# A change to a kernel

A Trainium2 kernel in raw Bass. Each change is traced through the code before it is run; then its result is given, and at the end why.

## The inputs

From the reference program:

~~~python
D_MODEL = 1024
BATCH = 1
SEQ = 256
DEPTH = 2
GRID_W = 64
CTX_LEN = 256
QBLK = 128
ROPE_THETA = 10000.0
EPS = 1e-6
NEG = -1e30
DH = 64
N_BRANCH = 4
BR_WIDTH = 8 * DH
H_A = 8
Q_LORA = 256
KV_LORA = 128
NOPE_A = 64
ROPE_A = 32
V_A = 64
H_B = 8
KV_B = 2
WINDOW = 128
H_C = 8
KH_MAX = 8
KW = 16
H_D = 8
KV_D = 2
D_FF = 256 * (-(-8 * D_MODEL // (3 * 256)))
MOD_CHUNKS = 6
IN_SPLITS = (
    ('a_cq', Q_LORA), ('a_ckv', KV_LORA), ('a_kr', ROPE_A),
    ('b_q', H_B * DH), ('b_k', KV_B * DH), ('b_v', KV_B * DH),
    ('c_q', H_C * DH), ('c_k', H_C * DH), ('c_v', H_C * DH),
    ('d_q', H_D * DH), ('d_k', KV_D * DH), ('d_v', KV_D * DH),
    ('gate', N_BRANCH * D_MODEL),
)
IN_COLS = sum(w for _, w in IN_SPLITS)
kernel_name = 'hybrid_gated_mixer_dit'
_drawn_inputs = setup_inputs
def setup_inputs(seed: int = 0) -> dict:
    key = jax.random.key(seed)
    ks = jax.random.split(key, 23)
    f32 = jnp.float32
    def nrm(k, shape, std):
        return jax.random.normal(k, shape, f32) * std
    def gain(k, n):
        return 1.0 + 0.05 * jax.random.normal(k, (DEPTH, n), f32)
    L = DEPTH
    return {
        'x': nrm(ks[0], (BATCH, SEQ, D_MODEL), 1.0),
        'c': nrm(ks[1], (BATCH, D_MODEL), 1.0),
        'ctx': nrm(ks[2], (BATCH, CTX_LEN, D_MODEL), 1.0),
        'c_ctx': nrm(ks[3], (D_MODEL,), 1.0),
        'w_mod': nrm(ks[4], (L, D_MODEL, MOD_CHUNKS * D_MODEL), 0.5 * D_MODEL ** -0.5),
        'b_mod': nrm(ks[5], (L, MOD_CHUNKS * D_MODEL), 0.02),
        'g_pre_mix': gain(ks[6], D_MODEL),
        'g_post_mix': gain(ks[7], D_MODEL),
        'g_pre_ffn': gain(ks[8], D_MODEL),
        'g_post_ffn': gain(ks[9], D_MODEL),
        'w_in': nrm(ks[10], (L, D_MODEL, IN_COLS), D_MODEL ** -0.5),
        'g_a_q': gain(ks[11], Q_LORA),
        'g_a_kv': gain(ks[12], KV_LORA),
        'w_a_uq': nrm(ks[13], (L, Q_LORA, H_A * (NOPE_A + ROPE_A)), Q_LORA ** -0.5),
        'w_a_ukv': nrm(ks[14], (L, KV_LORA, H_A * (NOPE_A + V_A)), KV_LORA ** -0.5),
        'sink_b': nrm(ks[15], (L, H_B), 0.5),
        'rpb_c': nrm(ks[16], (L, H_C, 2 * KH_MAX - 1, 2 * KW - 1), 0.2),
        'g_d_q': gain(ks[17], DH),
        'g_d_k': gain(ks[18], DH),
        'w_branch': nrm(ks[19], (L, N_BRANCH, BR_WIDTH, D_MODEL), BR_WIDTH ** -0.5),
        'w_out': nrm(ks[20], (L, D_MODEL, D_MODEL), D_MODEL ** -0.5),
        'w_ffn_in': nrm(ks[21], (L, D_MODEL, 2 * D_FF), D_MODEL ** -0.5),
        'w_ffn_out': nrm(ks[22], (L, D_FF, D_MODEL), D_FF ** -0.5),
    }
def setup_inputs(seed=0):
    import zlib
    import numpy as np
    out = dict(_drawn_inputs(seed))
    spreads = {}
    factors = {'g_pre_mix': 3.043,
     'g_post_ffn': 2.845,
     'g_a_q': 8.0,
     'g_a_kv': 4.893,
     'sink_b': 64.0,
     'rpb_c': 6.678,
     'g_d_q': 8.0,
     'g_d_k': 8.0}
    for name, (base, spread) in spreads.items():
        noise = np.random.default_rng([zlib.crc32(name.encode()), seed]).standard_normal(out[name].shape)
        drawn = base * np.exp(spread * noise) if base else spread * noise
        out[name] = jnp.asarray(drawn.astype(out[name].dtype))
    for name, factor in factors.items():
        out[name] = (out[name] * factor).astype(out[name].dtype)
    return out
~~~

## The kernel

This version passes the check below. Parts that the changes do not touch are left out, as marked.

~~~python
from contextlib import ExitStack
import math
import numpy as np
import concourse.bass as bass
from concourse import mybir
ALU = mybir.AluOpType
ACT = mybir.ActivationFunctionType
F32 = mybir.dt.float32
F32R = mybir.dt.float32r
AX_X = mybir.AxisListType.X
P = 128
DEPTH, D, SEQ, CTX, DFF, DH = 2, 1024, 256, 256, 2816, 64
NTOK = SEQ + CTX
KT = D // P
# ... lines 15 to 18 left out
QL, KVL, NOPE, ROPE = 256, 128, 64, 32
DA = NOPE + ROPE
WIDTHS = (('a_cq', QL), ('a_ckv', KVL), ('a_kr', ROPE), ('b_q', 512), ('b_k', 128), ('b_v', 128),
          ('c_q', 512), ('c_k', 512), ('c_v', 512), ('d_q', 512), ('d_k', 128), ('d_v', 128), ('gate', 4 * D))
OFF = {}
for _n, _w in WIDTHS:
    OFF[_n] = sum(w for _, w in WIDTHS[:len(OFF)])
# ... lines 26 to 35 left out
SET_PLACES = {('A', 9): (0, 0, 0, 0, 0, .45, .5, .5, .7), ('B', 7): (0, .1, .2, .35, .35, .6, .7),
              ('B', 20): (-.3, -.3, -.3, -.3, -.3, 0, 0, 0, 0, 0, 0, .34, .34, .4, .4, .4, .67, .67, .67, .67),
              ('D', 9): (0, .1, .2, .3, .3, .45, .55, .75, .8),
              ('D', 24): (-.2, -.2, -.2, -.2, -.2, 0, 0, 0, 0, 0, 0, .17, .17, .34, .34, .4, .4, .5, .51, .51, .76, .76, .76, .84)}
AT_START = (3, 4)
GATES = ((((0, AT_START[0], KT), (1, 0, 4)), ((1, 4, KT),), ((2, 0, KT),), ((3, 0, KT),)),
         (((0, AT_START[1], KT), (1, 0, KT)), ((2, 0, KT),), (), ((3, 0, KT),)))
AHEAD = 4
HALF = D // 2
WARM = 26
MOD_COLS = 256
MOD0 = 16 * P
# ... lines 48 to 55 stand in the diff
NFIRST, NKEPT, NCONST = CONST['power'][1], CONST['halves'][1], CONST['maskB'][1]
O_HI, O_LO, Q_AT, K_AT, V_AT, PT_AT = 0, 8192, 16384, 18432, 20480, 22528
ARENA = PT_AT + 4096
M_HI, M_LO = Q_AT, Q_AT + KT * NTOK
SUMS_AT = M_LO + KT * NTOK
H_HI, H_LO = 0, FT * NTOK
# ... lines 62 to 67 left out
RINGS = {'acc': 3, 'raw': 3, 'rawk': 1, 'tmp': 2, 'fil': 2, 'gate0': 14, 'gate': 8, 'gate2': 8, 'Q': 2, 'K': 2, 'V': 2, 'S': 2, 'P': 2, 'Pn': 2, 'T': 1,
         'PT': 2, 'pv': 1, 'w': W_RING, 'load': L_RING, 'merge': 1, 'spare': 1, 'b3': 1, 'b4': 1, 'bias': 2, 'tab': 2, 'small': 2, 'mod': 2, 'mod1': 4, 'modf': 1}
SIGNALS = {
# ... lines 71 to 74 left out
    'modw': ('mod_first', 'mod_acc'), 'modsum': ('mod_sum',), 'modadd': ('mod_ready',), 'coef': ('coef_ready',),
    'xsq': ('x_squares',), 'mstat': ('stat_mean', 'stat_rstd'), 'un0': ('x_normed',),
    'ym': ('piece_used',), 'ym_a': (), 'ym_b': ('piece_used',), 'yend': ('y_done',), 'warm': (),
    'ysq': ('ysq_done',), 'yg': ('y_scaled',), 'ystat': ('y_mean', 'y_rstd'),
    'ysum': ('y_first',), 'hn': ('h_new',), 'hsq': ('hsq_done',), 'hsum': ('h_first',), 'hstat': ('h_mean', 'h_rstd'),
    'un_a': ('un_left',), 'un_b': ('un_right',), 'ut': ('u_turned',), 'rowput': (), 'rowget': (),
# ... lines 81 to 88 stand in the diff
    'tr': ('p_turned',), 'trs': ('pt_hi', 'pt_lo'), 'pv': ('pv_done',), 'ov': ('o_hi', 'o_lo'),
    'gsig': ('gate_tanh',), 'gmul': ('gate_mul',), 'gacc': ('gate_acc',), 'ms': ('m_hi', 'm_lo'),
    'fsig': ('ffn_sig', 'ffn_silu'), 'fh': ('ffn_h', 'hid_hi', 'hid_lo'),
}
class ModPlan:
# ... lines 94 to 102 left out
    def rest(self, l):
        while self.late or self.todo and self.todo[0][1][0] <= l:
            self.some(1) if l == 0 else self.point(2)
        self.p.mods_done.append([key for kind, key, _ in self.p.steps if kind == 'modw'][-1])
# ... lines 107 to 135 left out
    def point(self, us):
# ... lines 137 to 141 left out
        while self.todo and self.todo[0][1][0] == self.layer:
# ... lines 143 to 150 left out
            else:
                self.late.append((key, 2))
class Plan:
    def __init__(self):
        self.steps, self.tile = [], {}
        self.slot, self.freed, self.users = {}, {}, {r: [] for r in RINGS}
# ... lines 157 to 160 left out
    def step(self, kind, key, **facts):
        self.steps.append((kind, key, facts))
        self.made.update((name, key) for name in SIGNALS[kind])
    def ready(self, ring):
        users, n = self.users[ring], RINGS[ring]
        return len(users) < n or self.made.issuperset(users[-n])
    def take(self, ring, key, *frees):
        users = self.users[ring]
        n = RINGS[ring]
        self.slot[ring, key] = len(users) % n
        self.freed[ring, key] = users[-n] if len(users) >= n else ()
        users.append(frees)
    def gemm(self, key, pieces, src, kt_of, rows, n, frees, need=(), ring='acc'):
# ... lines 174 to 189 left out
def build_plan():
    p = Plan()
    S = p.steps
# ... lines 193 to 202 left out
    def normed(key, l, which, side, cols, bank=None):
# ... lines 204 to 236 left out
        both = nts > 2
# ... lines 238 to 265 left out
        for i, (kind, side, kt) in enumerate(parts):
# ... lines 267 to 306 left out
    for l in range(DEPTH):
        last = l == DEPTH - 1
        nq = SEQ if last else NTOK
        ckv, kr, cq = (l, 'ckv'), (l, 'kr'), [(l, 'cq', 0), (l, 'cq', 1)]
        nm, first = (l, 'pre_mix'), ('first', l, 'mix')
        group(first, [(ckv, 'acc', [('rawsq_ready', ckv)], QL, P, NTOK), (cq[0], 'acc', [('rawsq_ready', cq[0])], 0, P, nq),
                      (cq[1], 'spare', [('rawsq_ready', cq[1])], P, P, nq),
                      (kr, 'merge', [('raw_ready', kr)], OFF['a_kr'] - NOPE, DA, NTOK)],
              [dict(w='w_in', l=l, row=kt, nk=1, cols=OFF['b_q'], starts=[0]) for kt in range(KT)],
              nm)
        if l == 0:
            for kt in range(KT + 1):
                if kt < KT and kt != 4:
                    normed((nm, 0, kt), 0, 0, None, NTOK)
                if kt:
# ... lines 322 to 325 left out
                    if kt == 4:
                        first_columns(1)
                        normed((nm, 0, kt), 0, 0, None, NTOK)
# ... lines 329 to 332 left out
        def proj(name, key, n, c0=0, cols=P, halves=None, frees=(), need=None):
            return p.gemm(key, win_pieces(l, name, c0, cols, halves), 'U', lambda j: range(4 * j, 4 * j + 4), cols, n,
                          frees, need or {})
        units = [('A', h, [h]) for h in range(8)] + [('B', j, [j, j + 4]) for j in range(4)] \
            + [('C', j, [2 * j, 2 * j + 1]) for j in range(4)] + [('D', j, [j, j + 4]) for j in range(4)]
        kgen, items, of_unit, first_head = {}, [], [], {}
        for b, j, heads in units:
# ... lines 340 to 345 left out
            of_unit.append(mine)
        last_item = {}
        for it in items:
# ... lines 349 to 352 left out
        TURN = 4 * 256
        def pieces_then(make, cost, count=2):
            steps = []
            def first():
                steps.extend(halved(make()))
                S.append(steps.pop(0))
            return [(cost / 2, first)] + [(cost / 2, lambda: S.append(steps.pop(0)))] * (2 * count - 1)
        def chain(key, kind, n, make, ring, gen, free, rows=P, g=None):
            out = pieces_then(make, piece_cost(n, 2), 1) if kind == 'A' else pieces_then(make, piece_cost(n))
            def evac():
                p.take('raw', key, ('op_hi', key), ('op_lo', key))
                p.step('evac', key, rows=(0, rows), n=n)
                if kind == 'D':
                    p.take('fil', key, ('stat_sum', key))
                    p.step('evacsq', key, rows=(0, rows), n=n)
            def stat():
                p.take('acc', ('stat', key), ('stat_mean', key))
                p.step('stat', key, srcs=[key], nh=2, dim=DH, n=n)
            def gain():
                p.take('acc', ('bc', key), ('normed', key))
# ... lines 373 to 383 stand in the diff
            if kind != 'C':
                out.append((0, evac))
# ... lines 386 to 392 stand in the diff
            def evac():
                p.take('raw', key, ('v_turned', key))
                p.step('evac', key, rows=(P - wide, P), n=NTOK)
            def turn():
                p.take('acc', ('vtr', key), ('v_lo', key))
                p.step('vtr', key, wide=wide)
            def store():
                p.take('V', gen, free)
                p.step('vs', key, wide=wide, dst=gen)
            if make:
                out += pieces_then(make, piece_cost(NTOK))
            return out + [(0, evac), (TURN, turn), (0, store)]
        def projection(u):
# ... lines 406 to 410 left out
            if b == 'A':
                key, qkey = (l, 'A', 'kv', j), (l, 'A', 'q', j)
                def kv():
                    S.extend(p.gemm(key, [dict(w='ukv', l=l, h=j)], 'ckv', lambda _: range(1), P, NTOK,
                                    [('op_lo', key), ('raw_ready', key)], {0: [('op_lo', ckv)]}))
                def kstore():
                    p.take('K', gen, kfree)
                    p.step('qks', key, src='acc', rows=(0, NOPE), n=NTOK, dst=('K', gen))
                qs = chain(qkey, 'A', nq, lambda: p.gemm(
                    qkey, [dict(w='uq', l=l, h=j)], 'cq', lambda _: range(2), DA, nq, [('raw_ready', qkey)],
                    {0: [('op_lo', cq[1]), ('op_lo', cq[0])]}), 'Q', u, qfree, rows=DA)
                vs = v_chain(key, gen, vfree, DH)
                return [*qs[:3], (piece_cost(NTOK, 1), kv), vs[0], qs[3], (0, kstore), vs[1], qs[4], vs[2]]
# ... lines 424 to 426 left out
            done = 'op_lo' if b == 'C' else 'rawsq_ready' if b == 'D' else 'raw_ready'
# ... lines 428 to 434 left out
            vs = v_chain(vkey, gen, vfree, P, lambda: proj(low + '_v', vkey, NTOK, c0=own,
                                                           frees=[('raw_ready', vkey)]))
            if b == 'C':
                return vs[:5] + ks + qs + vs[5:]
            if b == 'B':
                return ks[:5] + qs[:4] + [ks[5], qs[4], qs[5], ks[6], qs[6]] + vs
            k_raw, k_sum, k_norm, k_rot, k_store = ks[4:]
            q_raw, q_sum, q_norm, q_rot, q_store = qs[4:]
            v_raw, v_turn, v_store = vs[4:]
            return ks[:4] + [k_raw, *qs[:2], k_sum, *qs[2:4], q_raw, k_norm, q_sum, q_norm, k_rot, k_store, q_rot, q_store] \
                + vs[:4] + [v_raw, v_turn, v_store]
# ... lines 446 to 519 left out
        class Filler:
# ... lines 521 to 525 left out
            def ready(self, owed):
# ... lines 527 to 532 left out
            def half(self):
# ... lines 534 to 576 left out
        def run_slot(k, micro, owed):
# ... lines 578 to 580 left out
            while micro or fill.ready(owed):
                more = fill.ready(owed) or fill.half()
# ... lines 583 to 618 left out
        def latent(k, n):
            p.take('raw', k, ('op_hi', k), ('op_lo', k))
            p.take('fil', k, ('stat_sum', ckv if k == ckv else cq[1]))
            p.step('evac', k, rows=(0, P), n=n)
            p.step('evacsq', k, rows=(0, P), n=n)
# ... lines 624 to 626 left out
        def latent_rstd(nm, n):
            p.take('acc', ('bc', nm), ('normed', nm))
            p.step('bcast', nm, n=n)
        def latent_store(k, nm, n, col, dst):
            p.step('gn', k, bc=nm, n=n, g=(l, col))
            p.step('qks', k, src='raw', rows=(0, P), n=n, dst=dst)
# ... lines 633 to 636 left out
        p.take('rawk', kr, ('op_hi', kr), ('op_lo', kr))
        p.step('evac', kr, rows=(0, DA), n=NTOK)
        latent_sum(ckv, [ckv], KVL, NTOK)
        latent(cq[0], nq)
        gate_piece()
        latent_rstd(ckv, NTOK)
        latent(cq[1], nq)
        latent_sum(cq[1], cq, QL, nq)
# ... lines 645 to 652 stand in the diff
            gate_piece()
            fill.flush()
# ... lines 655 to 661 stand in the diff
            gate_piece()
        fill.flush()
        for cost, micro in projection((l, 'A', 0)):
            if cost == TURN:
                gate_piece()
# ... lines 667 to 671 left out
        for un, mine in enumerate(of_unit):
            if un + 1 < len(units):
                u2 = (l, *units[un + 1][:2])
                micro = projection(u2)
                if len(micro) > 9 or u2[1] == 'A':
# ... lines 677 to 835 left out
    for kind, key, _ in S:
        if kind in ('mm', 'mm_a', 'gmm', 'gmm_a', 'ym', 'ym_a') and key not in p.used:
            p.used.add(key)
            use.append(key)
    for key in use:
# ... lines 841 to 862 left out
    at = {(kind, key): i for i, (kind, key, _) in enumerate(order)}
# ... lines 864 to 866 left out
        for i, key in enumerate(keys):
# ... lines 868 to 876 left out
def build(nc, x, c, ctx, c_ctx, w_mod, b_mod, g_pre_mix, g_post_mix, g_pre_ffn, g_post_ffn, w_in, g_a_q, g_a_kv,
          w_a_uq, w_a_ukv, sink_b, bias_rows, g_d_q, g_d_k, w_branch, w_out, w_ffn_in, w_ffn_out, consts, out):
    plan = build_plan()
    steps, tile = plan.steps, plan.tile
    weights = dict(w_in=w_in, w_mod=w_mod, w_branch=w_branch, w_out=w_out, w_ffn_in=w_ffn_in, w_ffn_out=w_ffn_out)
    count, total = {}, {}
    for kind, key, f in steps:
# ... lines 884 to 887 left out
    for what, key in plan.loads:
# ... lines 889 to 899 left out
    with ExitStack() as es:
        def sb(name, shape, dt=F32):
            return es.enter_context(nc.sbuf_tensor(name, shape, dt))
        sem = {name: es.enter_context(nc.semaphore(name)) for name in total}
# ... lines 904 to 938 left out
        tmp = sb("tmp", [P, 2, NTOK])
# ... lines 940 to 947 left out
        rows = flat[:, 0:DEPTH * P].rearrange("p (l c) -> p l c", l=DEPTH)
# ... lines 949 to 961 left out
        bank = [es.enter_context(nc.psum_tensor(f"bank{i}", [P, 512], F32)) for i in range(8)]
        def const(name, rows_=P):
            return C[0:rows_, CONST[name][0]:CONST[name][1]]
        ident = const('ident')
# ... lines 966 to 980 left out
                eng.wait_ge(sem['piece_used'], count['piece_used', (key, end)])
# ... lines 982 to 985 left out
        def acc(key):
            if ('spare', key) in plan.slot:
                return bank[5]
            return bank[6] if ('merge', key) in plan.slot else bank[plan.slot['acc', key]]
# ... lines 990 to 1000 left out
        def raw(key):
            if ('rawk', key) in plan.slot:
                return Y[:, BT_AT:BT_AT + NTOK]
            at = RAW_AT + plan.slot['raw', key] * NTOK
            return Y[:, at:at + NTOK]
# ... lines 1006 to 1021 left out
        def z(at, n=NTOK):
# ... lines 1023 to 1059 left out
        def split_places(eng, key, f):
# ... lines 1061 to 1064 left out
                eng.wait_ge(sem['piece_used'], count['piece_used', last_piece(key)])
                src = acc(key)[r0:r1, 0:n]
            else:
                ready = 'roped' if ('roped', key) in count else 'normed'
                eng.wait_ge(sem[ready], count[ready, key])
# ... lines 1070 to 1098 left out
        def _(sp):
# ... lines 1100 to 1109 left out
            for l in range(DEPTH):
                sp.dma_start(rows[0:48, l, :], b_mod[l].rearrange("(k p) -> k p", p=P)).then_inc(s_rows, 16)
# ... lines 1112 to 1114 left out
                sp.dma_start(rows[80:82, l, :], g_a_q[l].rearrange("(k p) -> k p", p=P)).then_inc(s_rows, 16)
                sp.dma_start(rows[82:83, l, :], g_a_kv[l:l + 1, :]).then_inc(s_rows, 16)
                for i, g in enumerate((g_d_q, g_d_k)):
                    for half in range(2):
                        sp.dma_start(rows[83 + i:84 + i, l, half * DH:(half + 1) * DH],
                                     g[l:l + 1, :]).then_inc(s_rows, 16)
                sp.dma_start(sink[:, l, :], sink_b[l:l + 1, :].to_broadcast([P, 8])).then_inc(s_rows, 16)
            for at, (what, key) in enumerate(plan.loads):
# ... lines 1123 to 1133 left out
                if what == 'mod':
                    (l, ch), j = key
                    for name, k_ in plan.freed['mod1' if l else 'mod', key]:
# ... lines 1137 to 1145 left out
                for name, k_ in plan.freed['load', key]:
# ... lines 1147 to 1150 left out
                if pc['w'] == 'uq':
                    h = pc['h']
                    sp.dma_start(dst.rearrange("p (k m) -> p k m", k=2),
                                 w_a_uq[l, :, h * DA:(h + 1) * DA].rearrange("(k p) m -> p k m", p=P)).then_inc(done, 16)
# ... lines 1155 to 1172 left out
        def _(pool):
            for kind, key, f in steps:
                if kind in ('stat', 'mstat'):
# ... lines 1176 to 1181 left out
                    pool.tensor_tensor(stat[:, 1, 0:m], stat[:, 0, 0:m], const('power')[:, 0:m],
                                       ALU.pow).then_inc(sem['stat_rstd'], 1)
                elif kind in ('ystat', 'hstat'):
                    a, tt = kind[0], key[1]
                    at = 0 if a == 'y' else 3
                    pool.wait_ge(sem[a + '_mean'], count[a + '_mean', key])
# ... lines 1188 to 1196 stand in the diff
                    pool.wait_ge(sem['bias_full'], count['bias_full', key])
                    pool.wait_ge(sem['bias_hi'], count['bias_hi', key])
                    pool.tensor_tensor(bias_r(u, i, 1), Y[:, BT_AT:BT_AT + 384], bias_r(u, i, 0).bitcast(F32),
                                       ALU.subtract).then_inc(sem['bias_lo'], 1)
                elif kind == 'den':
                    pool.wait_ge(sem['rec_ready'], count['rec_ready', key])
                    for name, k_ in plan.freed['Pn', key]:
# ... lines 1204 to 1206 left out
                    pool.tensor_tensor(prob('Pn', key).rearrange("p (m k) -> p m k", m=m),
                                       prob('P', key).rearrange("p (m k) -> p m k", m=m),
                                       small[:, plan.slot['small', key], 10:10 + m].unsqueeze(2).to_broadcast([P, m, w]),
                                       ALU.mult).then_inc(sem['prob_ready'], 1)
                elif kind == 'split' and key in plan.on_pool:
# ... lines 1212 to 1215 left out
                    for name, k_ in plan.freed['w', key]:
                        pool.wait_ge(sem[name], count[name, k_])
                    pool.tensor_tensor(w_ring[:, slot, 1, 0:sz], load_ring[:, plan.slot['load', key], 0:sz],
                                       w_ring[:, slot, 0, 0:sz].bitcast(F32), ALU.subtract).then_inc(sem['w_lo_pool'], 1)
                elif kind == 'gacc':
# ... lines 1221 to 1227 left out
                    pool.tensor_tensor(a, a, fil[:, plan.slot['fil', ('gate', key)], 0:f['n']],
                                       ALU.add).then_inc(sem['gate_acc'], 1)
# ... lines 1230 to 1237 left out
        def _(act):
            for kind, key, f in steps:
# ... lines 1240 to 1247 left out
                elif kind == 'init':
                    act.wait_ge(s_const, 32)
                    act.activation(ident_r[:, :], ident, ACT.Copy).then_inc(s_init, 1)
# ... lines 1251 to 1254 left out
                elif kind == 'split':
                    sz = piece_size(tile[key[0]]['pieces'][key[1]])
                    act.wait_ge(load_sem[landed[key][0]], landed[key][1])
                    for name, k_ in plan.freed['w', key]:
# ... lines 1259 to 1292 left out
                elif kind == 'rowget':
# ... lines 1294 to 1297 left out
                    for side in range(f['sides']):
                        act.dma_start(gain_rows[:, side, :],
                                      gain_kept[l, g, side:side + 1, :].to_broadcast([P, D])).then_inc(s_get[l][g], 16)
# ... lines 1301 to 1325 left out
                elif kind in ('evac', 'evacsq'):
                    r0, r1 = f['rows']
                    n = f['n']
                    act.wait_ge(sem['piece_used'], count['piece_used', last_piece(key)])
                    src = acc(key)[r0:r1, 0:n]
                    if kind == 'evac':
                        for name, k_ in plan.freed.get(('raw', key), ()):
                            act.wait_ge(sem[name], count[name, k_])
                        act.activation(raw(key)[r0:r1, 0:n], src, ACT.Copy).then_inc(sem['raw_ready'], 1)
                    else:
                        for name, k_ in plan.freed['fil', key]:
                            act.wait_ge(sem[name], count[name, k_])
                        act.activation(fil[r0:r1, plan.slot['fil', key], 0:n], src,
                                       ACT.Square).then_inc(sem['rawsq_ready'], 1)
                elif kind == 'qks':
                    for d in split_places(act, key, f):
                        ins = act.activation(d[0], d[2], ACT.Copy)
                    ins.then_inc(sem['op_hi'], 1)
                elif kind == 'vs':
                    act.wait_ge(sem['v_turned'], count['v_turned', key])
# ... lines 1346 to 1348 left out
                    act.activation(dst, src, ACT.Copy).then_inc(sem['v_hi'], 1)
# ... lines 1350 to 1388 left out
                        act.wait_ge(sem['piece_used'], count['piece_used', (done, 0)])
# ... lines 1390 to 1393 left out
                    act.wait_ge(sem['piece_used'], count['piece_used', last_piece(('gate', key))])
# ... lines 1395 to 1406 left out
                    act.wait_ge(sem['piece_used'], count['piece_used', last_piece(('fa', key))])
# ... lines 1408 to 1417 left out
        def _(dve):
            for kind, key, f in steps:
# ... lines 1420 to 1443 left out
                elif kind == 'mod0add':
                    dve.wait_ge(sem['par_done'], count['par_done', 0])
                    dve.wait_ge(sem['mod0_sum'], count['mod0_sum', key])
                    for part, name in ((1, 'mod0_scale'), (0, 'mod0_shift')):
                        c0 = KT * part + 4 * key
                        dve.tensor_tensor(mod[:, 0, c0:c0 + 4, :],
                                          mod0_bank[:, 2 * c0:2 * c0 + 8].rearrange("p (c s) -> p c s", s=2),
                                          par[:, 0, c0:c0 + 4].unsqueeze(2).to_broadcast([P, 4, 2]),
                                          ALU.add).then_inc(sem[name], 1)
                elif kind == 'coef0':
# ... lines 1454 to 1456 left out
                    dve.scalar_tensor_tensor(out=coef[:, 0, 0, k0:k0 + 4, :], in0=mod[:, 0, KT + k0:KT + k0 + 4, :], scalar=1.0,
                                             in1=par[:, 0, 48 + k0:52 + k0].unsqueeze(2).to_broadcast([P, 4, 2]),
                                             op0=ALU.add, op1=ALU.mult).then_inc(sem['coef0_ready'], 1)
# ... lines 1460 to 1495 left out
                elif kind == 'modadd':
# ... lines 1497 to 1501 left out
                    dve.tensor_tensor(mod[:, l, c0:c1, 0:ns],
                                      sums[:, 0:2 * (c1 - c0)].rearrange("p (c s) -> p c s", s=2)[:, :, 0:ns],
                                      par[:, l, c0:c1].unsqueeze(2).to_broadcast([P, c1 - c0, ns]),
                                      ALU.add).then_inc(sem['mod_ready'], 1)
# ... lines 1506 to 1520 left out
                elif kind in ('stat', 'mstat'):
# ... lines 1522 to 1526 left out
                        dve.wait_ge(sem[f['after'][0]], count[f['after']])
# ... lines 1528 to 1530 left out
                    dve.tensor_scalar(stat[:, 0, 0:m], sums[:, 0:m], 1.0 / f['dim'], EPS, ALU.mult,
                                      ALU.add).then_inc(sem['stat_mean'], 1)
# ... lines 1533 to 1539 left out
                elif kind == 'yg':
# ... lines 1541 to 1545 left out
                    dve.tensor_tensor(ytok(tt, dh), y_bank(nmo, dh, tt)[:, :],
                                      gain_rows[:, tt // 2, dh * HALF:(dh + 1) * HALF], ALU.mult)\
                        .then_inc(sem['y_scaled'], 1)
                elif kind == 'ysum':
                    nmo, tt = key
                    dve.wait_ge(sem['ysq_done'], count['ysq_done', (nmo, 0, tt)])
                    dve.tensor_scalar(row_stat[:, 0, tt:tt + 1], y_sums[:, 0, tt:tt + 1], 1.0 / D, EPS, ALU.mult,
                                      ALU.add).then_inc(sem['y_first'], 1)
                elif kind == 'ystat':
# ... lines 1555 to 1557 left out
                    dve.scalar_tensor_tensor(out=row_stat[:, 1, tt:tt + 1], in0=y_sums[:, 1, tt:tt + 1], scalar=1.0 / D,
                                             in1=row_stat[:, 0, tt:tt + 1], op0=ALU.mult,
                                             op1=ALU.add).then_inc(sem['y_mean'], 1)
                elif kind == 'hn':
# ... lines 1562 to 1566 left out
                    dve.scalar_tensor_tensor(out=htok(tt, dh), in0=ytok(tt, dh), scalar=row_stat[:, 2, tt:tt + 1],
                                             in1=htok(tt, dh), op0=ALU.mult, op1=ALU.add).then_inc(sem['h_new'], 1)
                elif kind == 'hsum':
                    nmo, tt = key
                    dve.wait_ge(sem['hsq_done'], count['hsq_done', (nmo, tt, 0)])
                    dve.tensor_scalar(row_stat[:, 3, tt:tt + 1], h_sums[:, 0, tt:tt + 1], 1.0 / D, EPS, ALU.mult,
                                      ALU.add).then_inc(sem['h_first'], 1)
                elif kind == 'hstat':
# ... lines 1575 to 1577 left out
                    dve.scalar_tensor_tensor(out=row_stat[:, 4, tt:tt + 1], in0=h_sums[:, 1, tt:tt + 1], scalar=1.0 / D,
                                             in1=row_stat[:, 3, tt:tt + 1], op0=ALU.mult,
                                             op1=ALU.add).then_inc(sem['h_mean'], 1)
                elif kind in ('un_a', 'un_b'):
# ... lines 1582 to 1584 left out
                    dve.tensor_scalar(ytok(tt, dh), htok(tt, dh), row_stat[:, 5, tt:tt + 1], None,
                                      ALU.mult).then_inc(sem[name], 1)
# ... lines 1587 to 1592 left out
                elif kind == 'gn':
                    n = f['n']
                    l, col = f['g']
                    dve.wait_ge(sem['rstd_bcast'], count['rstd_bcast', f['bc']])
                    dve.wait_ge(sem['raw_ready'], count['raw_ready', key])
                    dve.scalar_tensor_tensor(out=raw(key)[:, 0:n], in0=raw(key)[:, 0:n], scalar=par[:, l, col:col + 1],
# ... lines 1599 to 1614 stand in the diff
                    dve.wait_ge(sem['op_hi'], count['op_hi', key])
                    for hi, lo, src in places:
                        ins = dve.tensor_tensor(lo, src, hi.bitcast(F32), ALU.subtract)
                    ins.then_inc(sem['op_lo'], 1)
                elif kind == 'vs':
                    dve.wait_ge(sem['v_hi'], count['v_hi', key])
                    dst, src = v_places(key, f, 1)
                    hi, _ = v_places(key, f, 0)
                    dve.tensor_tensor(dst, src, hi.bitcast(F32), ALU.subtract).then_inc(sem['v_lo'], 1)
                elif kind == 'bias':
# ... lines 1625 to 1629 left out
                    dve.scalar_tensor_tensor(
                        out=Y[:, BT_AT:BT_AT + 384].rearrange("p (j c) -> p j c", j=6),
                        in0=tab[:, k, :].rearrange("p (j c) -> p j c", j=6), scalar=float(DH) ** 0.5,
                        in1=const('maskC').unsqueeze(1).to_broadcast([P, 6, GRID]), op0=ALU.mult,
                        op1=ALU.add).then_inc(sem['bias_full'], 1)
                elif kind == 'mx':
# ... lines 1636 to 1640 left out
                    for name, k_ in plan.freed['small', key]:
# ... lines 1642 to 1645 left out
                    if u[1] == 'B':
                        dve.tensor_scalar(sm[:, 2:2 + m], sm[:, 0:m], sink8[:, u[0], h:h + 1], -scale_of(key), ALU.max,
                                          ALU.mult).then_inc(sem['negmax_ready'], 1)
                    else:
                        dve.tensor_scalar(sm[:, 2:2 + m], sm[:, 0:m], -scale_of(key), None,
                                          ALU.mult).then_inc(sem['negmax_ready'], 1)
                elif kind == 'sinksum':
# ... lines 1653 to 1655 left out
                    dve.tensor_tensor(sm[:, 8:8 + m], sm[:, 4:4 + m], sm[:, 6:6 + m], ALU.add)\
                        .then_inc(sem['sum_ready'], 1)
                elif kind == 'den':
# ... lines 1659 to 1662 left out
                    if key[0][1] == 'B':
# ... lines 1664 to 1675 left out
                elif kind == 'gmul':
# ... lines 1677 to 1679 left out
                    dve.wait_ge(sem['piece_used'], count['piece_used', last_piece(('up', key))])
                    if n_:
                        for name, k_ in plan.freed['fil', ('gate', key)]:
# ... lines 1683 to 1686 left out
                    dve.scalar_tensor_tensor(out=dst, in0=gate_tile(key)[:, 0:n], scalar=1.0,
                                             in1=acc(('up', key))[:, 0:n], op0=ALU.add,
                                             op1=ALU.mult).then_inc(sem['gate_mul'], 1)
# ... lines 1690 to 1696 left out
                elif kind == 'fsig':
# ... lines 1698 to 1700 left out
                    dve.tensor_tensor(t, t, acc(('fa', key))[:, 0:n], ALU.mult).then_inc(sem['ffn_silu'], 1)
                elif kind == 'fh':
                    n = f['n']
                    dve.wait_ge(sem['ffn_silu'], count['ffn_silu', key])
                    dve.wait_ge(sem['piece_used'], count['piece_used', last_piece(('fb', key))])
                    for name, k_ in plan.freed['fil', ('ffn', key)]:
                        dve.wait_ge(sem[name], count[name, k_])
                    dve.tensor_tensor(fil[:, plan.slot['fil', ('ffn', key)], 0:n],
                                      tmp[:, plan.slot['tmp', ('ffn', key)], 0:n], acc(('fb', key))[:, 0:n],
                                      ALU.mult).then_inc(sem['ffn_h'], 1)
        @block.tensor
        def _(pe):
# ... lines 1713 to 1717 left out
            for kind, key, f in steps:
                if kind == 'cin':
                    pe.wait_ge(sem['c_silu'], count['c_silu', key])
                    pe.transpose(acc(('cin',))[:, 0:16], crows[:, 2, :], ident[0:16, 0:16]).then_inc(sem['c_turned'], 1)
# ... lines 1722 to 1735 left out
                elif kind in ('mm', 'mm_a', 'mm_b'):
# ... lines 1737 to 1749 left out
                    half = (len(kts) + 1) // 2
# ... lines 1751 to 1756 left out
                        ins.then_inc(sem['piece_used'], 1)
# ... lines 1758 to 1793 left out
                elif kind == 'stat':
# ... lines 1795 to 1797 left out
                    for k in f['srcs']:
                        pe.wait_ge(sem['rawsq_ready'], count['rawsq_ready', k])
                    srcs = [fil[:, plan.slot['fil', k], :] for k in f['srcs']]
                    ones = const('ones') if nh == 1 else const('halves')
                    for tt in range(f['n'] // P):
                        for i, s in enumerate(srcs):
                            ins = pe.matmul(acc(('stat', key))[:, tt * nh:(tt + 1) * nh], s[:, tt * P:(tt + 1) * P], ones,
                                            start=i == 0, stop=i == len(srcs) - 1)
                    ins.then_inc(sem['stat_sum'], 1)
                elif kind in ('ym', 'ym_a', 'ym_b'):
# ... lines 1808 to 1816 left out
                    for tt in f['tts']:
                        if kt == 0:
                            for name, k_ in plan.freed[plan.ybank[nmo, dh, tt], ('yb', nmo, dh, tt)]:
# ... lines 1820 to 1825 left out
                        ins.then_inc(sem['piece_used'], 1)
# ... lines 1827 to 1829 left out
                elif kind == 'ut':
                    nm, side, kt = key
                    for name, k_ in plan.freed[f['ring'], ('ut', *key)]:
                        pe.wait_ge(sem[name], count[name, k_])
                    nmo = (nm[0], 'post_mix') if nm[1] == 'pre_ffn' else (nm[0] - 1, 'post_ffn')
                    ready = 'un_left' if kt < KT // 2 else 'un_right'
                    for i, tt in enumerate(f['tts']):
                        pe.wait_ge(sem[ready], count[ready, (nmo, tt)])
                        at = tt * D + kt * P
                        ins = pe.transpose(ut_bank(('ut', *key))[:, i * P:(i + 1) * P], Y[:, at:at + P], ident)
                    ins.then_inc(sem['u_turned'], 1)
                elif kind in ('gmm', 'gmm_a', 'gmm_b'):
# ... lines 1842 to 1844 left out
                    if kt == 0 and kind != 'gmm_b':
                        for k, ring, _, _, _, _ in g['members']:
                            for name, k_ in plan.freed[ring, k]:
# ... lines 1848 to 1868 left out
                        ins.then_inc(sem['piece_used'], 1)
                elif kind == 'bcast':
                    for name, k_ in plan.freed['acc', ('bc', key)]:
                        pe.wait_ge(sem[name], count[name, k_])
                    pe.wait_ge(sem['stat_wide'], count['stat_wide', key])
# ... lines 1874 to 1887 stand in the diff
                        pe.wait_ge(sem[name], count[name, k_])
                    pe.wait_ge(sem['raw_ready'], count['raw_ready', key])
                    for tt in range(4):
                        ins = pe.transpose(acc(('vtr', key))[:, tt * w:(tt + 1) * w],
                                           raw(key)[P - w:P, tt * P:(tt + 1) * P], ident[P - w:P, P - w:P])
                    ins.then_inc(sem['v_turned'], 1)
                elif kind == 'sc':
                    u, h, side, qt = key
                    pe.wait_ge(sem['op_lo'], count['op_lo', (u[0], 'A', 'q', u[2])])
                    pe.wait_ge(sem['op_lo'], count['op_lo', (u[0], 'A', 'kv', u[2])])
                    pe.wait_ge(sem['op_lo'], count['op_lo', (u[0], 'kr')])
                    for name, k_ in plan.freed['S', key]:
                        pe.wait_ge(sem[name], count[name, k_])
                    q = [staged('Q', u, a)[0:DA, :] for a in range(2)]
                    k = [staged('K', plan.kgen[u], a)[0:DA, :] for a in range(2)]
# ... lines 1903 to 1910 left out
                elif kind == 'sc2':
# ... lines 1912 to 1915 left out
                    pe.wait_ge(sem['op_lo'], count['op_lo', (l, b, 'q', j)])
                    pe.wait_ge(sem['op_lo'], count['op_lo', (l, b, 'k', gen[2])])
                    for it in both:
                        for name, k_ in plan.freed['S', it]:
                            pe.wait_ge(sem[name], count[name, k_])
                    q, k = ([staged(ring, gen_, a) for a in range(2)] for ring, gen_ in (('Q', u), ('K', gen)))
                    halves = (slice(0, DH), slice(DH, P))
                    biased = side == 'x' and b in 'BC'
                    for t in range(1 if side == 'x' else 2):
                        qs = slice(qt * P, (qt + 1) * P) if side == 'x' else slice(SEQ + t * P, SEQ + (t + 1) * P)
                        ks = slice(0, NTOK) if side == 'x' else slice(SEQ, NTOK)
                        to = slice(0, NTOK) if side == 'x' else slice(t * CTX, (t + 1) * CTX)
# ... lines 1928 to 1933 left out
                    for i, it in enumerate(both if biased else ()):
                        if b == 'B':
# ... lines 1936 to 1945 left out
                elif kind == 'tr':
                    for name, k_ in plan.freed['T', key]:
                        pe.wait_ge(sem[name], count[name, k_])
                    pe.wait_ge(sem['prob_ready'], count['prob_ready', key])
                    for i in range(4):
                        ins = pe.transpose(t_bank(key)[:, i * P:(i + 1) * P], prob('Pn', key)[:, i * P:(i + 1) * P], ident)
                    ins.then_inc(sem['p_turned'], 1)
                elif kind == 'pv':
                    u, h, side = key
                    for name, k_ in plan.freed['pv', key]:
                        pe.wait_ge(sem[name], count[name, k_])
                    gen = plan.kgen[u]
                    vkey = (u[0], 'A', 'kv', u[2]) if u[1] == 'A' else (u[0], u[1], 'v', gen[2])
                    pe.wait_ge(sem['v_lo'], count['v_lo', vkey])
                    pe.wait_ge(sem['pt_lo'], count['pt_lo', (u, h, side, 1 if side == 'x' else 0)])
                    c0 = v_column(u, h)
                    v = [staged('V', gen, a).rearrange("p (t w) -> p t w", t=4)[:, :, c0:c0 + DH] for a in range(2)]
                    tiles = range(4) if side == 'x' else range(2, 4)
                    for i, kt in enumerate(tiles):
                        ins = three(pv_bank[0:DH, 0:SEQ], [a[:, kt, :] for a in v],
                                    [pt(key, a)[:, i, :] for a in range(2)], i == 0, i == len(tiles) - 1)
                    ins.then_inc(sem['pv_done'], 1)
def constant_table():
    t = np.zeros((P, NCONST), np.float32)
# ... lines 1970 to 1998 stand in the diff
    put('maskB', np.concatenate([m[0:P], m[P:]], axis=1))
    qc = np.arange(P) % GRID
    c0 = np.clip(qc - KWIN // 2, 0, GRID - KWIN)
    kc = np.arange(GRID)
    put('maskC', np.where((kc[None] >= c0[:, None]) & (kc[None] < c0[:, None] + KWIN), 0.0, NEG))
    put('halves', np.kron(np.eye(2), np.ones((DH, 1))))
    put('ones', np.ones((P, 1)))
    put('power', np.full((P, 8), -0.5))
    return t
def bias_layout(rpb):
    a = np.arange(P)[:, None, None] // GRID
    qc = np.arange(P)[:, None, None] % GRID
    j = np.arange(6)[None, :, None]
    kc = np.arange(GRID)[None, None, :]
    dr = j - 2 - a + 7 + 0 * kc
    dc = np.clip(kc - qc, -(KWIN - 1), KWIN - 1) + (KWIN - 1) + 0 * j
    return np.ascontiguousarray(rpb[:, :, dr, dc].reshape(rpb.shape[0], rpb.shape[1], P, 6 * GRID))
# ... lines 2016 to 2018 left out
def kernel(**inputs):
# ... lines 2020 to 2023 left out
    for name in _INS:
        a = np.asarray(inputs[name])
        a = bias_layout(a) if name == 'rpb_c' else np.ascontiguousarray(a)
        arrays[f"in_{name}"] = a
        args.append(nc.dram_tensor(f"in_{name}", a.shape, mybir.dt.from_np(a.dtype), kind="ExternalInput").ap())
    arrays["in_consts"] = constant_table()
    args.append(nc.dram_tensor("in_consts", (P, NCONST), F32, kind="ExternalInput").ap())
    out = nc.dram_tensor("out_0", (1, SEQ, D), F32, kind="ExternalOutput").ap()
# ... lines 2032 to 2034 left out
~~~

## The check

Each version is built for the chip and then run in the instruction-level simulator with its race detector on. The run must end, and the outputs must be finite and agree with the reference within bounds. A version can fail by a data race, a semaphore race, a deadlock, NaN or inf, wrong values, a read of memory that it has not written, or a refusal by the build. The simulator fills memory that was never written with NaN and refuses most reads of bytes that still belong to an earlier tile. The race detector takes semaphore waits and drains, with what follows from them, as order. Queue order serves between TensorE's matmuls and transposes, except in the row-tile case below; on another engine it does not order a compute instruction's write after an earlier compute instruction's read, whatever the distance. It also counts as data races, when nothing orders them, two engines on one PSUM bank and 32-partition quadrant, reads included; two matmuls from different row tiles of one tiling mode into one bank and quadrant; and two Pool instructions in which different Q7 cores both read or both write the same 16 partitions, the cores being counted from each operand's start partition. A wait on an engine's compute instruction covers its earlier compute instructions. Most reads of SBUF or PSUM bytes last written under another tensor's name are refused, padding included.

## Change 1, to the kernel above

~~~diff
--- before.py
+++ after.py
@@ -48,8 +48,10 @@
 MOD0_BANKS = ((5, 6), (3, 7))
 MOD0_DVE = 3 * P
 ROWS = 85
+ROPE_ROWS = {'A': (NOPE, DA), 'B': (0, P)}
+SWAPPED = {t: [i // half * half + (i + half // 2) % half for i in range(32)] for t, half in (('A', ROPE // 2), ('B', DH // 2))}
 CONST = {}
-for _n, _w in (('ident', 128), ('ones', 1), ('power', 8), ('rotB', 128), ('rotA', 128), ('cosB', 256), ('sinB', 256),
+for _n, _w in (('ident', 128), ('ones', 1), ('power', 8), ('cosB', 256), ('sinB', 256),
                ('cosA', 256), ('sinA', 256), ('maskC', 64), ('halves', 2), ('maskB', 512)):
     CONST[_n] = (CONST[_p][1] if CONST else 0, (CONST[_p][1] if CONST else 0) + _w)
     _p = _n
@@ -81,8 +83,8 @@
     'gmm': ('piece_used',), 'gmm_a': (), 'gmm_b': ('piece_used',),
     'stat': ('stat_sum', 'stat_mean', 'stat_rstd', 'stat_wide'),
     'bcast': ('rstd_bcast',), 'apA': ('ap_full', 'ap_hi'), 'apB': ('ap_lo',),
-    'evac': ('raw_ready',), 'evacsq': ('rawsq_ready',), 'gn': ('normed',), 'rot': ('rotated',),
-    'rope': ('rope_sin', 'rope_cos', 'roped'), 'qks': ('op_hi', 'op_lo'), 'vtr': ('v_turned',), 'vs': ('v_hi', 'v_lo'),
+    'evac': ('raw_ready',), 'evacsq': ('rawsq_ready',), 'gn': ('normed',),
+    'rope': ('rope_turn', 'rope_sin', 'rope_cos', 'roped'), 'qks': ('op_hi', 'op_lo'), 'vtr': ('v_turned',), 'vs': ('v_hi', 'v_lo'),
     'tab': (), 'bias': ('bias_full', 'bias_hi', 'bias_lo'),
     'sc': ('scores',), 'sc2': ('scores',), 'second': ('scores',), 'mx': ('max_ready', 'negmax_ready'), 'ex': ('exp_done',),
     'sinksum': ('sum_ready',), 'den': ('rec_ready', 'prob_ready'),
@@ -373,11 +375,8 @@
                 p.step('bcast', key, n=n)
                 p.step('gn', key, bc=key, n=n, g=g)
             def rotate():
-                t = 'A' if kind == 'A' else 'B'
-                p.take('acc', ('rot', key), ('rope_sin', key))
-                p.step('rot', key, rows=rows, t=t, normed=kind == 'D')
                 p.take('tmp', ('rope', key), ('roped', key))
-                p.step('rope', key, rows=rows, t=t)
+                p.step('rope', key, t='A' if kind == 'A' else 'B', normed=kind == 'D')
             def store():
                 p.take(ring, gen, free)
                 p.step('qks', key, src='acc' if kind == 'C' else 'raw', rows=(0, rows), n=n, dst=(ring, gen))
@@ -386,7 +385,7 @@
             if kind == 'D':
                 out += [(2 * n, stat), (4 * n, gain)]
             if kind != 'C':
-                out.append((TURN, rotate))
+                out.append((0, rotate))
             return out + [(0, store)]
         def v_chain(key, gen, free, wide, make=None):
             out = []
@@ -645,8 +644,6 @@
         latent_store(ckv, ckv, NTOK, 82, ('ckv', 0))
         gate_piece()
         latent_rstd(cq[1], nq)
-        p.take('acc', ('rot', kr), ('rope_sin', kr))
-        p.step('rot', kr, rows=DA, t='A', normed=False)
         fill.flush()
         gate_piece()
         if l:
@@ -655,7 +652,7 @@
         for t, k in enumerate(cq):
             latent_store(k, cq[1], nq, 80 + t, ('cq', t))
         p.take('tmp', ('rope', kr), ('roped', kr))
-        p.step('rope', kr, rows=DA, t='A')
+        p.step('rope', kr, t='A', normed=False)
         p.step('qks', kr, src='raw', rows=(NOPE, DA), n=NTOK, dst=('kr', 0))
         gate_piece()
         if l:
@@ -1188,9 +1185,9 @@
                     pool.tensor_tensor(row_stat[:, at + 2, tt:tt + 1], row_stat[:, at + 1, tt:tt + 1],
                                        const('power')[:, 0:1], ALU.pow).then_inc(sem[a + '_rstd'], 1)
                 elif kind == 'rope':
-                    r = f['rows']
-                    pool.wait_ge(sem['rotated'], count['rotated', key])
-                    pool.tensor_tensor(raw(key)[0:r, 0:SEQ], raw(key)[0:r, 0:SEQ], const('cos' + f['t'], r),
+                    r = slice(0, ROPE_ROWS[f['t']][1])
+                    pool.wait_ge(sem['rope_turn'], count['rope_turn', key])
+                    pool.tensor_tensor(raw(key)[r, 0:SEQ], raw(key)[r, 0:SEQ], const('cos' + f['t'])[r, :],
                                        ALU.mult).then_inc(sem['rope_cos'], 1)
                 elif kind == 'bias':
                     u, i = key
@@ -1599,16 +1596,18 @@
                                              in1=acc(('bc', f['bc']))[:, 0:n], op0=ALU.mult,
                                              op1=ALU.mult).then_inc(sem['normed'], 1)
                 elif kind == 'rope':
-                    r = f['rows']
-                    t = tmp[0:r, plan.slot['tmp', ('rope', key)], 0:SEQ]
-                    dve.wait_ge(sem['rotated'], count['rotated', key])
+                    r = slice(*ROPE_ROWS[f['t']])
+                    t = tmp[r, plan.slot['tmp', ('rope', key)], 0:SEQ]
+                    ready = 'normed' if f['normed'] else 'raw_ready'
+                    dve.wait_ge(sem[ready], count[ready, key])
                     for name, k_ in plan.freed['tmp', ('rope', key)]:
                         dve.wait_ge(sem[name], count[name, k_])
-                    dve.tensor_tensor(t, acc(('rot', key))[0:r, 0:SEQ], const('sin' + f['t'], r),
-                                      ALU.mult).then_inc(sem['rope_sin'], 1)
+                    dve.stream_shuffle(t, raw(key)[r, 0:SEQ], SWAPPED[f['t']]).then_inc(sem['rope_turn'], 1)
+                    dve.wait_ge(sem['rope_turn'], count['rope_turn', key])
+                    dve.tensor_tensor(t, t, const('sin' + f['t'])[r, :], ALU.mult).then_inc(sem['rope_sin'], 1)
                     dve.wait_ge(sem['rope_sin'], count['rope_sin', key])
                     dve.wait_ge(sem['rope_cos'], count['rope_cos', key])
-                    dve.tensor_tensor(raw(key)[0:r, 0:SEQ], raw(key)[0:r, 0:SEQ], t, ALU.add)\
+                    dve.tensor_tensor(raw(key)[r, 0:SEQ], raw(key)[r, 0:SEQ], t, ALU.add)\
                         .then_inc(sem['roped'], 1)
                 elif kind == 'qks':
                     places = split_places(dve, key, f)
@@ -1874,14 +1873,6 @@
                     for tt in range(f['n'] // P):
                         ins = pe.transpose(acc(('bc', key))[:, tt * P:(tt + 1) * P], wide[:, tt * P:(tt + 1) * P], ident)
                     ins.then_inc(sem['rstd_bcast'], 1)
-                elif kind == 'rot':
-                    r = f['rows']
-                    for name, k_ in plan.freed['acc', ('rot', key)]:
-                        pe.wait_ge(sem[name], count[name, k_])
-                    ready = 'normed' if f['normed'] else 'raw_ready'
-                    pe.wait_ge(sem[ready], count[ready, key])
-                    pe.matmul(acc(('rot', key))[0:r, 0:SEQ], const('rot' + f['t'], r)[:, 0:r], raw(key)[0:r, 0:SEQ],
-                              start=True, stop=True).then_inc(sem['rotated'], 1)
                 elif kind == 'vtr':
                     w = f['wide']
                     for name, k_ in plan.freed['acc', ('vtr', key)]:
@@ -1970,29 +1961,22 @@
     def put(name, v):
         t[:v.shape[0], CONST[name][0]:CONST[name][0] + v.shape[1]] = v
     tok = np.arange(SEQ)
-    def rope(d, rows_):
+    def rope(d):
         half = d // 2
         inv = 10000.0 ** (-np.arange(half // 2, dtype=np.float64) * 2.0 / half)
-        cos, sin, rot = np.ones((d, SEQ)), np.zeros((d, SEQ)), np.zeros((d, d))
+        cos, sin = np.ones((d, SEQ)), np.zeros((d, SEQ))
         for ax, pos in enumerate((tok // GRID, tok % GRID)):
             ang = inv.astype(np.float32)[:, None] * pos.astype(np.float32)[None, :]
             for k in range(2):
                 r = slice(ax * half + k * (half // 2), ax * half + (k + 1) * (half // 2))
-                cos[r], sin[r] = np.cos(ang), np.sin(ang)
-            for i in range(half // 2):
-                a, b = ax * half + i, ax * half + half // 2 + i
-                rot[b, a], rot[a, b] = -1.0, 1.0
-        return cos, sin, rot
-    cos, sin, rot = rope(DH, P)
+                cos[r], sin[r] = np.cos(ang), np.sin(ang) * (1.0 if k else -1.0)
+        return cos, sin
+    cos, sin = rope(DH)
     put('cosB', np.concatenate([cos, cos]))
     put('sinB', np.concatenate([sin, sin]))
-    put('rotB', np.kron(np.eye(2), rot))
-    cos, sin, rot = rope(ROPE, DA)
+    cos, sin = rope(ROPE)
     put('cosA', np.concatenate([np.ones((NOPE, SEQ)), cos]))
     put('sinA', np.concatenate([np.zeros((NOPE, SEQ)), sin]))
-    r = np.zeros((DA, DA))
-    r[NOPE:, NOPE:] = rot
-    put('rotA', r)
     put('ident', np.eye(P))
     q = np.arange(SEQ)
     m = np.where(np.abs(q[:, None] - q[None, :]) <= 128, 0.0, NEG)
~~~

### Trace

1. The hunks, in order.
- Constants: adds `ROPE_ROWS` (A: 64..96, B: 0..128) and `SWAPPED`, a 32-entry permutation; drops `rotB` and `rotA` from `CONST`, so later columns move down by 256.
- `SIGNALS`: removes `rot` and `rotated`; `rope` gains `rope_turn`.
- `rotate()`: no `acc` slot, no `rot` step; `rope` now carries `t` and `normed`.
- `chain`: the cost of `rotate` goes from `TURN` to 0.
- The `kr` prologue: its `acc` take and `rot` step go; `rope` gets `normed=False`.
- Pool `rope`: waits `rope_turn`, multiplies `raw` rows 0..96 (A) or 0..128 (B) by cos.
- DVE `rope`: waits `raw_ready` or `normed`, shuffles `raw` into `tmp`, multiplies by sin, adds; rows 64..96 (A) or 0..128 (B).
- PE `rot` block removed.
- `constant_table`: no `rot`; the sign moves into sin.

2. Does the shuffle equal the old matmul? The old form was `lhsT.T @ raw`, so out[m] = sum over k of rot[k, m]·raw[k]. With `rot[b, a] = -1` and `rot[a, b] = 1`: out[a] = −raw[b], out[b] = +raw[a], where a is the first half of an axis (k = 0) and b the second.
For A, half = 16: i = 0 → 8, 7 → 15, 8 → 0, 15 → 7, 16 → 24, 31 → 16 + (39 mod 16) = 23. In `rope(32)` half = 16, the pairs are (0..7, 8..15) and (16..23, 24..31). They agree.
For B, half = 32: 0 → 16, 15 → 31, 16 → 0, 31 → 15. In `rope(64)` each axis is 32 rows with pairs 16 apart; two heads give four such blocks, one per 32 partitions.
Each map is its own inverse (0 ↔ 8, 0 ↔ 16), so gather or scatter reading gives the same tile. The sin rows with k = 0 carry −1, those with k = 1 carry +1: t[a] = −sin·raw[b], t[b] = sin·raw[a]. The values match.

3. Constants. `const` and `put` both go through `CONST`, and `NFIRST, NKEPT, NCONST` are derived from it; `NFIRST` ends at `power`, column 137, as before. `const('sinA')[64:96, :]` holds the rope sin, as `sinA` stacks 64 zero rows above it. `cosA` rows 0..64 are ones, so Pool leaves the NOPE rows unchanged. The constant load and the placing of `C` are left out. The table only shrinks.

4. Are the operands legal? The shuffle reads and writes SBUF, fp32, shape [32, 256] from partition 64 for A and [128, 256] from 0 for B. The Trainium skill (VectorE: DVE Perf Modes) describes the shuffle as a 32-way permute, which fits a 32-entry mask on quadrant-aligned rows; how the builder checks the mask, it does not say. The same page warns of a hang when two SBUF inputs start in different quadrants: `t` and `sin` both start at 64 (or 0), and so do `raw` and `t`. Pool starts all three operands at partition 0 because of `slice(0, ...)`, so each Q7 core keeps its own 16 partitions. No new operand is in PSUM.

5. Who writes `raw` before the shuffle reads it? `evac` writes `raw(key)[r0:r1, 0:n]` with rows (0, 96) for A queries and `kr`, (0, 128) for B and D, and n ≥ 256. The wait is `raw_ready`, or `normed` for D after `gn`. This is the wait that left with the PE block, now on DVE. `t` is written by the shuffle on exactly the rows later read.

6. The chain for one key, the n-th `rope` step. DVE: shuffle → `rope_turn` = n; `dve.wait_ge(rope_turn)` → sin multiply → `rope_sin` = n; Pool waits `rope_turn` ≥ n → overwrites `raw` → `rope_cos` = n; DVE waits both, adds, `roped` = n. Could Pool overwrite `raw` while the shuffle reads it? The `rope_turn` wait closes this. Are rows 0..64, which the shuffle does not read, ordered after the ACT `evac`? The shuffle followed the `raw_ready` wait and Pool follows the shuffle. `split_places` waits `roped`, which follows `rope_cos`, so those rows are covered for `qks` too. Each new semaphore has one incrementing engine, in step order.

7. `tmp` slot reuse, ring of 2: ropes 1 and 2 take slots 0 and 1 with nothing to wait on, rope 3 waits `roped` of rope 1. The loop over `plan.freed['tmp', ...]` stands before the shuffle, now the first writer. A `B` rope after an `A` rope writes more rows, all behind the same wait.

8. Waits lost with `rot`: the `acc` slot wait, and the `rope_sin` wait that the third later taker made. `take` now hands each bank to the next taker with `users[-n]`, that is the frees of its true previous user. In `ckv, cq0` then `bc`, the ring simply shifts by one. Did PE need the lost `raw_ready` wait to cover an `evac` read of a bank? A queries free on `raw_ready`, `kr` in the `merge` ring frees on `raw_ready`, and D frees on `rawsq_ready`, which follows `evac` on ACT and so covers it. The banks keep their own waits.

9. Can the shifted ring wait on a later step? Unit A, order: q gemm halves, evac, kv gemm, v evac, rotate, kstore, vtr, qstore, vs. Takes were q, kv, rot, vtr; now q, kv, vtr. Next head: q' waits on q (`raw_ready`), kv' on kv (`op_lo`, `raw_ready`), vtr' on vtr (`v_lo`), all made earlier in the plan. Unit B: k, q, v, vtr; v waits on the prior unit, vtr on k's `raw_ready`. Unit D: k, q, stat k, bc k, stat q, bc q, v, vtr; bc k waits k's `rawsq_ready`, stat q waits q's, bc q waits `stat_mean` of k, v waits `normed` of k, vtr waits `stat_mean` of q. Each was emitted before. Prologue: if `latent_sum` takes `acc` (its body is left out), `bc ckv` waits on ckv, stat cq on cq0, `bc cq` on stat ckv, as before; the taker after is freed one slot earlier in the sequence, by `normed` of ckv, already stepped. Gate fillers that also take slots are left out.

10. New engine cycle? Pool now waits on DVE's shuffle, and DVE waits on Pool's cos, both inside one step. Earlier Pool steps (`den`, `split`, `stat`) wait on steps earlier in the common order, which DVE has issued before reaching the shuffle. No cycle forms from the printed lines.

11. The cost change. In `for cost, micro in projection((l, 'A', 0))`, `if cost == TURN: gate_piece()` fired for rotate and `vs[1]`, and now fires once. One gate piece per layer is issued later, and costs in `run_slot` shift. The lines that drain the rest are left out; the author changed this cost with the plan, and in `run_slot` the printed `ready` test guards ring takes of the fillers.

12. Weighing. Values, operand placement, semaphore order and slot reuse close on printed lines, and no fault was found. The riskiest new access is Pool's in-place cos multiply on `raw` against the shuffle's read, closed by `pool.wait_ge(sem['rope_turn'], ...)`. What remains open is the builder's handling of `stream_shuffle` on 128 partitions and the reshuffled filler schedule, neither decided by the printed code. The forecast is a pass.

Verdict before the run: it passes the check (chance of passing: 80 in 100).

### Result

The version passed the check. It also gave the right result on a Trainium2 chip.

## Why change 1 passed

A near version failed with a data race:

~~~text
RaceCondition: Serialization hazard (Pool instruction with Q7 core 4 reading SBUF partitions 64-79 then Pool instruction with Q7 core 0 reading SBUF partitions 64-79): the earlier instruction is Pool instruction #18 and engine Pool is only synchronized with Pool instructions through #16 when the current instruction issues; two Q7 cores both reading, or both writing, the same 16 SBUF partitions at the same time can corrupt data and hang the Pool engine (seen on trn2 hardware). Make the Pool engine wait for the earlier instruction's completion before it issues the current one.
Earlier instruction:
[cut]
~~~

From that version to this one:

~~~diff
--- before.py
+++ after.py
@@ -1186,5 +1186,5 @@
                                        const('power')[:, 0:1], ALU.pow).then_inc(sem[a + '_rstd'], 1)
                 elif kind == 'rope':
-                    r = slice(*ROPE_ROWS[f['t']])
+                    r = slice(0, ROPE_ROWS[f['t']][1])
                     pool.wait_ge(sem['rope_turn'], count['rope_turn', key])
                     pool.tensor_tensor(raw(key)[r, 0:SEQ], raw(key)[r, 0:SEQ], const('cos' + f['t'])[r, :],
~~~

The weakest place was Pool's cos multiply for type A. DVE works on `ROPE_ROWS['A']`, rows 64 to 96, but Pool uses `slice(0, ROPE_ROWS[f['t']][1])`, rows 0 to 96. The 64 extra rows are multiplied by the ones stacked at the top of `cosA`, so values do not change. The passing kernel was protected the same way, by `[0:r]`.

The near version used `slice(*ROPE_ROWS[f['t']])`, which starts at partition 64. The rule comes from the check and the message: cores are counted from the operand's start partition, and two cores must not both read the same 16 partitions unordered. From start 64, core 0 reads 64-79. From start 0, those belong to core 4 (4 × 16 = 64). The later instruction has core 0 on 64-79, so it starts at 64: it is the A multiply, since the one line that differs moves only that start. #18 has core 4 there, so it starts at 0; which Pool step it is, the cut message does not show. The `rope` block waits only on `rope_turn`, and Pool was synchronized through #16. Starting at 0 keeps each partition on one core.

The Trainium skill (GPSIMD Engine Reference) agrees that consecutive Pool instructions are no barrier between cores. No chip run of the near version is shown.

The trace in hindsight. One sentence is misplaced: step 8 lets the ring shift by one in "`ckv, cq0` then `bc`", but the removed `('rot', kr)` take stood after `latent_rstd(cq[1], nq)`, so in that prologue only later takers shift, as step 9 has it. Step 4 decided it, with "Pool starts all three operands at partition 0", though step 12 ranked the `rope_turn` wait above that line as the chief risk. The shuffle maps, the signs, the 256 columns, column 137 and the ring takes of step 9 recount correctly.

Steps 3, 9 and 11 rested on left-out lines and said so. Step 7's "slots 0 and 1 with nothing to wait on" assumed no earlier `tmp` taker in the omitted plan code. The result settles both open doubts: the builder accepts `stream_shuffle` on 128 partitions, and the shifted filler schedule runs to the end.

To carry over. When a change narrows the partition range of a step shared by DVE and Pool, check the start partition of every Pool operand. A start other than that of unordered neighbouring Pool instructions puts a different Q7 core on any 16 partitions that both read or both write.
